# A change to a kernel

A Trainium2 kernel in Tile for eight cores. Each change is traced through the code before it is run; then its result is given, and at the end why.

## The inputs

From the reference program:

~~~python
D_MODEL = 2048
BATCH = 1
SEQ = 256
DEPTH = 1
CHUNK = 64
NORM_EPS = 1e-6
RWKV_HEAD_DIM = 64
RWKV_HEADS = D_MODEL // RWKV_HEAD_DIM
RWKV_DECAY_LORA = 96
RWKV_AAA_LORA = 96
RWKV_GATE_LORA = 256
RWKV_GN_EPS = 64e-5
GDN_HEAD_DIM = 128
GDN_HEADS = D_MODEL // GDN_HEAD_DIM
GDN_CONV = 4
D_FF = -(-8 * D_MODEL // (3 * 256)) * 256
RWKV_SPLITS = (D_MODEL, D_MODEL, D_MODEL, RWKV_DECAY_LORA, RWKV_AAA_LORA, RWKV_GATE_LORA)
RWKV_COLS = sum(RWKV_SPLITS)
IN_SPLITS = (RWKV_COLS, 3 * D_MODEL, D_MODEL, GDN_HEADS, GDN_HEADS, D_MODEL, D_MODEL)
IN_COLS = sum(IN_SPLITS)
kernel_name = 'hybrid_rwkv7_gdn_sandwich_block'
_drawn_inputs = setup_float32
def setup_float32(seed: int = 0) -> dict:
    key = jax.random.key(0)
    ks = jax.random.split(key, 26)
    L, D = DEPTH, D_MODEL
    nrm = lambda kk, shape, s: s * jax.random.normal(kk, shape, jnp.float32)
    gain = lambda kk, shape: 1.0 + nrm(kk, shape, 0.05)
    dt = jnp.exp(jax.random.uniform(ks[21], (L, GDN_HEADS), jnp.float32, math.log(1e-3), math.log(1e-1)))
    return {
        'x': nrm(ks[0], (BATCH, SEQ, D), 1.0),
        'norm_mix_pre': gain(ks[1], (L, D)),
        'norm_mix_post': gain(ks[2], (L, D)),
        'norm_ffn_pre': gain(ks[3], (L, D)),
        'norm_ffn_post': gain(ks[4], (L, D)),
        'w_in': nrm(ks[5], (L, D, IN_COLS), D ** -0.5),
        'rwkv_mix': jax.random.uniform(ks[6], (L, RWKV_COLS), jnp.float32),
        'rwkv_w0': jnp.linspace(-5.0, 1.0, D, dtype=jnp.float32)[None, :] + nrm(ks[7], (L, D), 0.1),
        'rwkv_w2': nrm(ks[8], (L, RWKV_DECAY_LORA, D), 0.1 * RWKV_DECAY_LORA ** -0.5),
        'rwkv_a0': nrm(ks[9], (L, D), 0.1),
        'rwkv_a2': nrm(ks[10], (L, RWKV_AAA_LORA, D), 0.1 * RWKV_AAA_LORA ** -0.5),
        'rwkv_g2': nrm(ks[11], (L, RWKV_GATE_LORA, D), RWKV_GATE_LORA ** -0.5),
        'rwkv_k_k': 0.85 + nrm(ks[12], (L, D), 0.05),
        'rwkv_k_a': gain(ks[13], (L, D)),
        'rwkv_r_k': nrm(ks[14], (L, RWKV_HEADS, RWKV_HEAD_DIM), 0.1),
        'rwkv_ln_w': gain(ks[15], (L, D)),
        'rwkv_ln_b': nrm(ks[16], (L, D), 0.02),
        'gdn_conv_w': nrm(ks[17], (L, GDN_CONV, 3 * D), GDN_CONV ** -0.5),
        'gdn_a_log': jnp.log(jax.random.uniform(ks[18], (L, GDN_HEADS), jnp.float32, 1.0, 16.0)),
        'gdn_dt_bias': dt + jnp.log(-jnp.expm1(-dt)),
        'gdn_norm_w': gain(ks[19], (L, GDN_HEAD_DIM)),
        'w_out': nrm(ks[20], (L, D, D), D ** -0.5),
        'ffn_w_gate': nrm(ks[22], (L, D, D_FF), D ** -0.5),
        'ffn_w_up': nrm(ks[23], (L, D, D_FF), D ** -0.5),
        'ffn_w_down': nrm(ks[24], (L, D_FF, D), D_FF ** -0.5),
    }
def setup_float32(seed=0):
    import zlib
    import numpy as np
    out = dict(_drawn_inputs(seed))
    spreads = {}
    factors = {'rwkv_w2': 8.0, 'rwkv_k_k': 4.411, 'rwkv_ln_b': 5.102}
    for name, (base, spread) in spreads.items():
        noise = np.random.default_rng([zlib.crc32(name.encode()), seed]).standard_normal(out[name].shape)
        drawn = base * np.exp(spread * noise) if base else spread * noise
        out[name] = jnp.asarray(drawn.astype(out[name].dtype))
    for name, factor in factors.items():
        out[name] = (out[name] * factor).astype(out[name].dtype)
    return out
def setup_inputs():
    return {k: jnp.asarray(v).astype(jnp.bfloat16) for k, v in setup_float32(0).items()}
~~~

## The kernel

This version passes the check below. Parts that the changes do not touch are left out, as marked.

~~~python
import numpy as np
import ml_dtypes
import concourse.bass as bass
from concourse import mybir
from concourse.kernels.custom_comms import mesh
BF = mybir.dt.bfloat16
F32 = mybir.dt.float32
U16 = mybir.dt.uint16
A = mybir.ActivationFunctionType
M = mybir.AluOpType
AXL = mybir.AxisListType
G8 = [list(range(8))]
AX = ("core_a", "core_b", "hbm")
D = 2048
KC = 16
CDEC = -0.5 * float(np.exp(-0.5))
def input_shard_spec():
    s = {}
    for n in ["rwkv_w0", "rwkv_a0", "rwkv_k_k", "rwkv_k_a", "rwkv_ln_w", "rwkv_ln_b",
              "gdn_a_log", "gdn_dt_bias", "norm_mix_post", "norm_ffn_post"]:
        s[n] = (None, AX)
    s["rwkv_r_k"] = (None, AX, None)
    for n in ["rwkv_w2", "rwkv_a2", "rwkv_g2", "w_out", "ffn_w_gate", "ffn_w_up", "ffn_w_down"]:
        s[n] = (None, None, AX)
    return s
# ... lines 26 to 45 left out
def kernel(tc, ins, outs):
    nc = tc.nc
    V, S, P, T = nc.vector, nc.scalar, nc.gpsimd, nc.tensor
    SP = nc.sync
# ... lines 50 to 53 left out
    with ExitStack() as es:
# ... lines 55 to 61 left out
        def proj_ps():
            return pj.tile([128, 512], F32, name="proj", tag="proj")
        def sc_ps(t=None):
            if t is None:
                t = "AB"[sc_ps.n % 2]
                sc_ps.n += 1
            return ps.tile([128, 512], F32, name="sc" + t, tag="sc" + t)
        sc_ps.n = 0
        def tr_ps():
            return pt.tile([128, 1024], BF, name="tr", tag="tr")
        def sm_ps():
            return pm.tile([128, 512], F32, name="sm", tag="sm")
        es_early = ExitStack()
        erl = es_early.enter_context(tc.sbuf_pool(name="early", bufs=1, side="right"))
        def eb(shape, dt, name, tag=None):
            return erl.tile(shape, dt, name=name, tag=tag or name)
        es_rec = ExitStack()
        cur = [es_rec.enter_context(tc.sbuf_pool(name="rec", bufs=1))]
        def sb(shape, dt, name, tag=None, bufs=None):
            return cur[0].tile(shape, dt, name=name, tag=tag or name, bufs=bufs)
        def fl(ap):
            n = len(ap.shape)
            if n == 3:
                return ap.rearrange("p a b -> p (a b)")
            if n == 4:
                return ap.rearrange("p a b c -> p (a b c)")
            return ap
        def run(*gens):
            gens = list(gens)
            while gens:
                for g in list(gens):
                    try:
                        next(g)
                    except StopIteration:
                        gens.remove(g)
        st_ = {}
        BG = []
        def pump(n=1):
            for _ in range(n):
                for g in list(BG):
                    if next(g, StopIteration) is StopIteration:
                        BG.remove(g)
        def chain(*gens):
            for g in gens:
                yield from g
# ... lines 107 to 109 left out
        mk = cp.tile([128, len(names), 128], BF, name="mk")
        idt = cp.tile([128, 128], BF, name="idt")
        ident = idt[:]
        x_tm = sb([128, 2, 2048], BF, "x_tm", tag="xm")
        rowsA = cp.tile([16, 128], BF, name="rowsA")
        neghalf = cp.tile([128, 16], F32, name="neghalf")
        epst = cp.tile([128, 1], F32, name="epst")
        ones1 = cp.tile([128, 1], BF, name="ones1")
        mf = cp.tile([128, 2, 128], F32, name="mf")
        rowsB = cp.tile([10, 128], BF, name="rowsB")
        rowm = cp.tile([1, 448], BF, name="rowm")
        mix3 = cp.tile([3, 256], BF, name="mix3")
        vec = cp.tile([128, 20], F32, name="vec")
        MK = {n: mk[:, i, :] for i, n in enumerate(names)}
        identf, trif = mf[:, 0, :], mf[:, 1, :]
        wlo = wp.tile([128, KC, 60], BF, name="wlo")
        xn = sb([128, KC, 256], BF, "xn")
        xss = sb([128, 2], F32, "xss")
        vecA = cp.tile([128, 16], F32, name="vecA")
        rowsC = cp.tile([21, 128], BF, name="rowsC")
        agb = cp.tile([128, 2, 2], BF, name="agb")
        cvr = cp.tile([4, 3, 256], BF, name="cvr")
# ... lines 132 to 134 left out
        rst = cp.tile([128, 4, 128], BF, name="rst")
        pq = eb([128, 3, 2, 259], BF, "pq")
        w13 = kp.tile([128, 3, 256], BF, name="w13")
        xt0 = kp.tile([128, 2048], BF, name="xt0")
        xo = kp.tile([128, 2, 256], BF, name="xo")
        RZ = [sb([128, 5, 4, 128], BF, "RZ%d" % g) for g in range(2)]
        def wtile(name):
            wtile.n += 1
            return wp.tile([128, KC, 256], BF, name=name, tag="w%d" % ((wtile.n - 1) % 7))
        wtile.n = 0
        def wload(name, c0, w=None):
            if w is None:
                w = wtile(name)
            SP.dma_start(out=w[:], in_=w_in[:, :, bass.ds(pid_s * 256 + c0, 256)])
            return w
        def rsq(src, n, scale, eps, name, dt=F32):
            t = sb([128, n], F32, name + "_t")
            V.tensor_scalar(t[:], src, scale, eps, M.mult, M.add)
            r = sb([128, n], dt, name + "_r")
            P.tensor_tensor(r[:], t[:], neghalf[:, 0:n], M.pow)
            return r
        def rsqA(src, n, scale, eps, name):
            t = sb([128, n], F32, name + "_t")
            S.activation(t[:], src, A.Sqrt, scale=scale, bias=eps)
            r = sb([128, n], F32, name + "_r")
            V.reciprocal(r[:], t[:])
            return r
# ... lines 162 to 164 left out
        with tc.manual_schedule():
# ... lines 166 to 171 left out
            actw = cp.tile([128, 1], F32, name="actw")
# ... lines 173 to 212 left out
            tps = [tr_ps(), pj.tile([128, 1024], BF, name="xtp", tag="proj"), pj.tile([128, 1024], BF, name="xtp", tag="proj"),
                   ps.tile([128, 1024], BF, name="xtp", tag="scA")]
# ... lines 215 to 246 left out
            MM = sb([128, 2, 4, 2, 2, 128], BF, "MM", tag="xm")
            MKT = MM[:, 0]
            MBT = MM[:, 1]
# ... lines 250 to 258 left out
        def proj_g(res, w, c0=0, m0=128, m1=128, c1=128, step=8):
            pp = proj_ps()
            res.append(pp)
            n = 0
            for m, (c, w_) in enumerate(((c0, m0), (c1, m1))):
                for k in range(KC):
                    T.matmul(pp[0:w_, m * 256:(m + 1) * 256], w[:, k, c:c + w_], xn[:, k, :], start=k == 0, stop=k == KC - 1)
                    n += 1
                    if n % step == 0:
                        yield
        def proj(w, c0=0, m0=128, m1=128, c1=128):
            res = []
            for _ in proj_g(res, w, c0, m0, m1, c1):
                pump()
            return res[0]
        def shiftmix(out, src, np_, mc, oc):
            S.activation(out[0:np_, :], src[0:np_, :], A.Identity, scale=oc[0:np_])
            V.scalar_tensor_tensor(out[0:np_, 1:256], src[0:np_, 0:255], mc[0:np_], out[0:np_, 1:256], M.mult, M.add)
        def shiftmix2(dst, src, i0, di):
            for j in range(2):
                S.activation(dst[:, j, :], src[:, j * 256:(j + 1) * 256], A.Identity, scale=omm[:, i0 + di * j:i0 + di * j + 1])
            for j in range(2):
                V.scalar_tensor_tensor(dst[:, j, 1:256], src[:, j * 256:j * 256 + 255], vec[:, i0 + di * j:i0 + di * j + 1], dst[:, j, 1:256], M.mult, M.add)
        def col(i, src=None):
            return (src or vec)[:, i:i + 1]
        es_lo.close()
        hwall = [kp.tile([128, 8, 256], BF, name="hwall%d" % c) for c in range(2)]
        mall = [kp.tile([128, 8, 256], BF, name="mall%d" % c) for c in range(2)]
        ssa = [kp.tile([128, 8, 1], F32, name="ssa%d" % c) for c in range(2)]
        ss2a = [kp.tile([128, 8, 1], F32, name="ss2a%d" % c) for c in range(2)]
# ... lines 289 to 291 left out
        def ag(dst, src, cc=cc, sems=sems_a):
            s_ = sems.pop(0)
            cc.remote_dma_broadcast_einops(dst, src, remote_sem=s_, repeat="R p f -> S p R f")
            cc.wait_inc(s_, 16, acquire=[dst])
        wk = wload("wk", 2048, wk_)
        w2a2 = wp.tile([96, 2, 256], BF, name="w2a2")
# ... lines 298 to 301 left out
        g2 = wp.tile([128, 2, 256], BF, name="g2")
        SP.dma_start(out=g2[:], in_=ins["rwkv_g2"][0].rearrange("(k p) c -> p k c", p=128))
        wz = wload("wz", 6592 + 6144)
        wga = wload("wga", 14816)
        wgb = wload("wgb", 14816 + 2048)
        be = sb([128, 2, 2], F32, "be")
        S.activation(be[:], ba[:, :, 0:2], A.Tanh, scale=0.5)
# ... lines 309 to 330 left out
        cvw = cp.tile([128, 24], F32, name="cvw")
        V.tensor_copy(cvw[:], trc[:, 0:24])
        dg = kp.tile([128, 24, 128], BF, name="dg", tag="dgx")
        def gproj(g, w):
            res = []
            yield from proj_g(res, w)
            S.activation(pq[:, g, :, 3:259], res[0][:].rearrange("p (h t) -> p h t", h=2), A.Identity)
            for i in range(g * 8, g * 8 + 8):
                V.tensor_scalar(dg[:, i, :], ident, cvw[:, i:i + 1], None, M.mult)
        def conv(g, nm):
            cps = sc_ps()
            for h in range(2):
                for tap in range(4):
                    T.matmul(cps[:, h * 256:(h + 1) * 256], dg[:, (g * 2 + h) * 4 + tap, :], pq[:, g, h, tap:tap + 256], start=tap == 0, stop=tap == 3)
            t_ = sb([128, 512], BF, "tsil", bufs=2)
            S.activation(t_[:], cps[:], A.Tanh, scale=0.5)
            s2 = eb([128, 2, 256], BF, "s2" + nm)
            V.scalar_tensor_tensor(fl(s2[:]), t_[:], 1.0, cps[:], M.add, M.mult)
            return s2
        run(gproj(1, wgk))
        k2 = conv(1, "k")
        run(gproj(0, wgq))
        q2 = conv(0, "q")
        trb = tr_ps()
# ... lines 355 to 364 left out
        omm = cp.tile([128, 20], F32, name="omm")
        V.tensor_scalar(omm[:], vec[:], -1.0, 1.0, M.mult, M.add)
        hv = cp.tile([128, 4], F32, name="hv")
        V.tensor_scalar(hv[:], vec[:, 0:4], 0.5, None, M.mult)
        nvec = cp.tile([128, 10], F32, name="nvec")
        V.tensor_scalar(nvec[:], vec[:, 0:10], -1.0, None, M.mult)
        blkrk = cp.tile([128, 2, 128], BF, name="blkrk")
# ... lines 372 to 417 left out
        S.activation(scl[:], scl[:], A.Exp, scale=CDEC)
        run(gproj(2, wgv))
        v2 = conv(2, "v")
        qh = sb([128, 2, 256], BF, "qh")
# ... lines 422 to 426 left out
        QK = sb([128, 4, 128], BF, "QK")
        Xb = sb([128, 4, 128], BF, "Xb")
        Kd = sb([128, 2, 128], BF, "Kd")
        def gdn_scores():
# ... lines 431 to 445 left out
            GB = sc_ps()
# ... lines 447 to 452 left out
            V.tensor_scalar(ngc[:], gc[:], -1.0, None, M.mult)
            dTi = st_["dTi"] = sb([128, 4, 128], BF, "dTi")
            for q in range(4):
                S.activation(dTi[:, q, :], GB[:, q * 128:(q + 1) * 128], A.Exp, bias=ngc[:, q:q + 1])
# ... lines 457 to 482 left out
            NT = sb([128, 4, 128], BF, "NT")
# ... lines 484 to 493 left out
        def gdn_tok():
            pqk = sc_ps()
            for c in range(2):
                for h in range(2):
                    q = c * 2 + h
                    cs = slice(c * 128, (c + 1) * 128)
                    T.matmul(pqk[:, q * 128:(q + 1) * 128], kh[:, h, cs], qh[:, h, cs], start=True, stop=True)
            dTi = st_["dTi"]
            V.tensor_tensor(fl(QK[:]), pqk[:], fl(dTi[:]), M.mult)
            yield
# ... lines 504 to 515 left out
        def levels(g):
            tg = "A" if g == 0 else "B"
            gs = slice(g * 4, g * 4 + 4)
            Tc, Yc = T0[:, gs, :], Y0[:, gs, :]
            for li, b in enumerate((2, 4, 8, 16, 32)):
                def half(ap, w):
                    return ap.rearrange("p (n w b) -> p n w b", w=2, b=b)[:, :, w, :]
                def half4(ap, w):
                    return ap.rearrange("p q (n w b) -> p q n w b", w=2, b=b)[:, :, :, w, :]
                def ps4(t):
                    return t[:, 0:256].rearrange("p (q n b) -> p q n b", q=4, b=b)
                R = RZ[g % 2][:, li]
                p1 = sc_ps(tg)
                for q in range(4):
                    T.matmul(p1[:, q * 64:(q + 1) * 64], Nn[:, g * 4 + q, :], half(Yc[:, q, :], 1), start=True, stop=True)
                V.copy_predicated(half4(R, 1), half(MK["u%d" % b], 1).unsqueeze(1).to_broadcast([128, 4, 64 // b, b]).bitcast(U16), ps4(p1))
                yield
                p3 = sc_ps(tg)
                for q in range(4):
                    T.matmul(p3[:, q * 64:(q + 1) * 64], Tc[:, q, :], half(R[:, q, :], 1), start=True, stop=True)
                p2 = sc_ps(tg)
                for q in range(4):
                    T.matmul(p2[:, q * 64:(q + 1) * 64], R[:, q, :], half(Tc[:, q, :], 0), start=True, stop=True)
                S.activation(half4(Yc, 1), ps4(p3), A.Identity)
                if g < 2:
                    S.activation(half4(Tc, 0), ps4(p2), A.Identity)
                else:
                    V.tensor_copy(half4(Tc, 0), ps4(p2))
                if g == 2:
                    P.tensor_copy(R, ident.unsqueeze(1).to_broadcast([128, 4, 128]))
                yield
            p1 = sc_ps(tg)
            for q in range(4):
                T.matmul(p1[0:64, q * 64:(q + 1) * 64], Nn[64:128, g * 4 + q, 0:64], Yc[64:128, q, 64:128], start=True, stop=True)
            R6 = sb([64, 4, 64], BF, "R6%d" % g)
            S.activation(fl(R6[:]), p1[0:64, 0:256], A.Identity)
            yield
            p3 = sc_ps(tg)
            for q in range(4):
                T.matmul(p3[0:64, q * 64:(q + 1) * 64], Tc[0:64, q, 0:64], R6[:, q, :], start=True, stop=True)
            V.tensor_copy(Yc[0:64, :, 64:128], p3[0:64, 0:256].rearrange("p (q t) -> p q t", q=4))
            yield
        run(gdn_scores())
        BG += [levels(2), gdn_tok()]
        pk = proj(wk)
        k_ = sb([128, 2, 256], BF, "k_")
# ... lines 562 to 570 left out
            S.activation(sqk[:, j, :], k_[:, j, :], A.Square, scale=col(KK + j))
        sm1 = sm_ps()
        for tt in range(2):
            for j in range(2):
                o = (tt * 2 + j) * 2
                T.matmul(sm1[:, o:o + 2], sqk[:, j, tt * 128:(tt + 1) * 128], MK["hind"][:, 0:2], start=True, stop=True)
        rn = rsq(sm1[:, 0:8], 8, 1.0, 1e-6, "rn", BF)
        rne = sb([128, 8, 64], BF, "rne")
        V.tensor_copy(rne[:], rn[:].unsqueeze(2).to_broadcast([128, 8, 64]))
        trc = tr_ps()
        T.transpose(trc[:, 0:21], rowsC[:], idt[0:21, 0:21])
        vecC = cp.tile([128, 21], F32, name="vecC")
        S.activation(vecC[:], trc[:, 0:21], A.Identity)
        LNW, LNB, GNW = 0, 2, 20
        wff = vecC[:, 4:20]
        rnb = sc_ps()
        for tt in range(2):
            for j in range(2):
                o = (tt * 2 + j) * 2
                T.matmul(rnb[:, (j * 2 + tt) * 128:(j * 2 + tt + 1) * 128], fl(rne[:, o:o + 2, :]), ident,
                         start=True, stop=True)
        kkh = sb([128, 4, 128], BF, "kkh")
        V.tensor_tensor(fl(kkh[:]), fl(kk_[:]), rnb[:], M.mult)
        RA = sb([128, 2, 2, 2, 128], BF, "RA")
        r4 = r_[:].rearrange("p j (c t) -> p (j c) t", c=2)
        RAv = RA[:].rearrange("p j c w t -> p (j c) w t")
        V.tensor_tensor(RAv[:, :, 1, :], kkh[:], ep[:, :, 0:128], M.mult)
        Bt_ = sb([128, 2, 2, 128], BF, "Bt_")
        Bv = Bt_[:].rearrange("p j c t -> p (j c) t")
        V.tensor_tensor(Bv, an[:].rearrange("p j (c t) -> p (j c) t", c=2), kkh[:], M.mult)
        V.tensor_tensor(Bv, Bv, em[:], M.mult)
        V.tensor_tensor(RAv[:, :, 0, :], r4, ep[:, :, 1:129], M.mult)
        kf = sb([128, 2, 256], BF, "kf")
        for j in range(2):
            S.activation(kf[:, j, :], an[:, j, :], A.Identity, scale=col(KA + j, nvec), bias=col(KA + j, omm))
        V.tensor_tensor(kf[:], kf[:], k_[:], M.mult)
        Kt_ = sb([128, 2, 2, 128], BF, "Kt_")
        V.tensor_tensor(Kt_[:].rearrange("p j c t -> p (j c) t"), kf[:].rearrange("p j (c t) -> p (j c) t", c=2), em[:], M.mult)
        q1 = sb([128, 2, 256], BF, "q1")
        V.tensor_tensor(q1[:], r_[:], kf[:], M.mult)
        pump(2)
        def mask_bc(i, n):
            return mk[:, i, :].unsqueeze(1).to_broadcast([128, n, 128]).bitcast(U16)
        iLE, iGT, iL1, iU1 = (names.index(n_) for n_ in ("le", "gt", "l1", "u1"))
        def hsel(t, c, h2):
            return t[:, c * 4:c * 4 + 4, :].rearrange("p (j h) t -> p h j t", h=2)[:, h2]
        def scores(c, tg):
            for h2 in range(2):
                hp = slice(h2 * 64, h2 * 64 + 64)
                pn = sc_ps(tg)
                for j in range(2):
                    T.matmul(pn[:, j * 128:(j + 1) * 128], RA[hp, j, c, 1, :], Bt_[hp, j, c, :], start=True, stop=True)
                pb = sc_ps(tg)
                for j in range(2):
                    T.matmul(pb[:, j * 256:(j + 1) * 256], Bt_[hp, j, c, :], RA[hp, j, c, :, :].rearrange("p w t -> p (w t)"), start=True, stop=True)
                yield
                pn4 = pn[:, 0:256].rearrange("p (j t) -> p j t", j=2)
                V.copy_predicated(hsel(Nn, c, h2), mask_bc(iGT, 2), pn4)
                V.copy_predicated(hsel(T0, c, h2), mask_bc(iL1, 2), pn4)
                pb4 = pb[:].rearrange("p (j w t) -> p j w t", j=2, w=2)
                V.copy_predicated(hsel(Y0, c, h2), mask_bc(iU1, 2), pb4[:, :, 1, :])
                V.copy_predicated(MBT[:, :, c, 0, :].rearrange("p (j h) t -> p h j t", h=2)[:, h2], mask_bc(iLE, 2), pb4[:, :, 0, :])
        def scores_k(c, tg):
            for h2 in range(2):
                hp = slice(h2 * 64, h2 * 64 + 64)
                pkk = sc_ps(tg)
                for j in range(2):
                    T.matmul(pkk[:, j * 256:(j + 1) * 256], Kt_[hp, j, c, :], RA[hp, j, c, :, :].rearrange("p w t -> p (w t)"), start=True, stop=True)
                yield
                for j in range(2):
                    V.copy_predicated(MKT[:, j * 2 + h2, c, :, :].rearrange("p w t -> p (w t)"), mk[:, iLE:iLE + 2, :].rearrange("p w t -> p (w t)").bitcast(U16),
                                      pkk[:, j * 256:(j + 1) * 256])
        def vside():
            res = []
            yield from proj_g(res, wv)
            pv = res[0]
            v_ = sb([128, 2, 256], BF, "v_")
            shiftmix2(v_, pv[:], MIX + 2, 3)
            tv = tr_ps()
            for c in range(2):
                for j in range(2):
                    T.transpose(tv[:, (c * 2 + j) * 128:(c * 2 + j + 1) * 128], v_[:, j, c * 128:(c + 1) * 128], ident)
            Vt = st_["Vt"] = sb([128, 2, 256], BF, "Vt")
            S.activation(fl(Vt[:]), tv[:, 0:512], A.Identity)
            yield
            tk = tr_ps()
            for i, t_ in enumerate((Kt_, Bt_)):
                for j in range(2):
                    T.transpose(tk[:, (i * 2 + j) * 128:(i * 2 + j + 1) * 128], t_[:, j, 0, :], ident)
            KBt = st_["KBt"] = sb([128, 2, 256], BF, "KBt")
            S.activation(fl(KBt[:]), tk[:, 0:512], A.Identity)
            yield
            bo = sc_ps("B")
            for j in range(2):
                T.matmul(bo[:, j * 256:(j + 1) * 256], blkrk[:, j, :], q1[:, j, :], start=True, stop=True)
            bv = st_["bv"] = sb([128, 512], BF, "bv")
            V.tensor_tensor(bv[:], bo[:], fl(v_[:]), M.mult)
            for j in range(2):
                S.activation(bv[:, j * 256:(j + 1) * 256], bv[:, j * 256:(j + 1) * 256], A.Identity, bias=col(LNB + j, vecC))
            ogp = sc_ps("B")
            for j in range(2):
                for k in range(2):
                    T.matmul(ogp[:, j * 256:(j + 1) * 256], g2[:, k, j * 128:(j + 1) * 128], sg[:, k, :], start=k == 0, stop=k == 1)
            og = st_["og"] = sb([128, 2, 256], BF, "og")
            S.activation(fl(og[:]), ogp[:], A.Identity)
        ya = sb([128, 2, 256], BF, "ya")
        S0p = sb([128, 2, 128], BF, "S0p")
        z2 = sb([128, 2, 256], BF, "z2")
        def gate_g(w, nm, dst, c):
            pp = proj_ps()
            for m in range(2):
                for k in range(KC):
                    T.matmul(pp[:, m * 128:(m + 1) * 128], w[:, k, m * 128:(m + 1) * 128], xn[:, k, c * 128:(c + 1) * 128], start=k == 0, stop=k == KC - 1)
                    if k % 8 == 7 and (m, k) != (1, KC - 1):
                        yield
            t_ = sb([128, 2, 128], BF, "tg" + nm, tag="tsil", bufs=2)
            S.activation(fl(t_[:]), pp[:, 0:256], A.Tanh, scale=0.5)
            cs = slice(c * 128, (c + 1) * 128)
            src = pp[:, 0:256].rearrange("p (j t) -> p j t", j=2) if nm == "z" else dst[:, :, cs]
            V.scalar_tensor_tensor(dst[:, :, cs], t_[:], 1.0, src, M.add, M.mult)
            yield
        def gate(w, nm, dst, c):
            run(gate_g(w, nm, dst, c))
        def rw_x(c):
            xp = sc_ps("A")
            for j in range(2):
                if c == 1:
                    T.matmul(xp[:, j * 128:(j + 1) * 128], RA[:, j, 1, 1, :], S0p[:, j, :], start=True, stop=False, skip_group_check=True)
                for h2 in range(2):
                    h = j * 2 + h2
                    T.matmul(xp[:, h * 64:(h + 1) * 64], MKT[:, h, c, 1, :], Vt[:, c, h * 64:(h + 1) * 64], start=c == 0, stop=True, skip_group_check=True)
            Xs = st_["Xs%d" % c] = sb([128, 256], BF, "Xs", bufs=2)
            S.activation(Xs[:], xp[:, 0:256], A.Identity)
            yield
        def rw_out(c):
            Xs = st_["Xs%d" % c]
            tg = "AB"[c]
            up = sc_ps(tg)
            yp = sc_ps(tg)
            for j in range(2):
                if c == 1:
                    T.matmul(yp[:, j * 128:(j + 1) * 128], RA[:, j, 1, 0, :], S0p[:, j, :], start=j == 0, stop=False, skip_group_check=True)
                for h2 in range(2):
                    h = j * 2 + h2
                    hs = slice(h * 64, (h + 1) * 64)
                    T.matmul(yp[:, hs], MKT[:, h, c, 0, :], Vt[:, c, hs], start=c == 0 and h == 0, stop=False, skip_group_check=True)
            for h in range(4):
                T.matmul(up[:, h * 64:(h + 1) * 64], Y0[:, c * 4 + h, :], Xs[:, h * 64:(h + 1) * 64], start=True, stop=True)
            U_ = sb([128, 256], BF, "U_", bufs=2)
            S.activation(U_[:], up[:, 0:256], A.Identity)
            yield
            for h in range(4):
                hs = slice(h * 64, (h + 1) * 64)
                T.matmul(yp[:, hs], MBT[:, h, c, 0, :], U_[:, hs], start=False, stop=True, skip_group_check=True)
            bs = sb([128, 4, 6], F32, "bs", bufs=2)
            st = sb([128, 4, 2], F32, "st", bufs=2)
            for h in range(4):
                V.bn_stats(bs[:, h, :], yp[:, h * 64:(h + 1) * 64])
            for h in range(4):
                V.bn_aggr(st[:, h, :], bs[:, h, :])
            rs = rsq(st[:, :, 1], 4, 1.0, 64e-5, "gn%d" % c)
            yc = sb([128, 4, 64], F32, "yc")
            V.tensor_tensor(yc[:], yp[:, 0:256].rearrange("p (h t) -> p h t", h=4), st[:, :, 0:1].to_broadcast([128, 4, 64]), M.subtract)
            if c == 0:
                sps = sc_ps(tg)
                for j in range(2):
                    js = slice(j * 128, (j + 1) * 128)
                    T.matmul(sps[:, js], KBt[:, 0, js], Vt[:, 0, js], start=True, stop=False)
                    T.matmul(sps[:, js], KBt[:, 1, js], U_[:, js], start=False, stop=True)
                for j in range(2):
                    V.scalar_tensor_tensor(S0p[:, j, :], sps[:, j * 128:(j + 1) * 128], scl[:, j:j + 1], MK["blk"], M.mult, M.mult)
            yield
            yn = sb([128, 4, 64], BF, "yn", bufs=2)
            V.tensor_tensor(yn[:], yc[:], rs[:].unsqueeze(2).to_broadcast([128, 4, 64]), M.mult)
            yield
            ty = tr_ps()
            for j in range(2):
                T.transpose(ty[:, j * 128:(j + 1) * 128], fl(yn[:])[:, j * 128:(j + 1) * 128], ident)
            cs = slice(c * 128, (c + 1) * 128)
            V.tensor_tensor(ya[:, :, cs], ty[:, 0:256].rearrange("p (j t) -> p j t", j=2), og[:, :, cs], M.mult)
            V.tensor_tensor(mx[:, c], ya[:, :, cs], yb[:, :, cs], M.add)
            yield
        Sg = sb([128, 2, 128], BF, "Sg")
        mx = kp.tile([128, 2, 2, 128], BF, name="mx")
        hgn = cp.tile([128, 1], F32, name="hgn")
        V.tensor_scalar(hgn[:], vecC[:, GNW:GNW + 1], 0.5, None, M.mult)
        yb = sb([128, 2, 256], BF, "yb")
        def gd_out(c):
            if c == 0:
                Xc = Xb[:, 0:2, :]
            else:
                wps = sc_ps("BA"[c])
                for h in range(2):
                    T.matmul(wps[:, h * 128:(h + 1) * 128], kh[:, h, 128:256], Sg[:, h, :], start=True, stop=True)
                for h in range(2):
                    T.matmul(wps[:, 256 + h * 128:256 + (h + 1) * 128], qh[:, h, 128:256], Sg[:, h, :], start=True, stop=True)
                X1 = sb([128, 2, 128], BF, "X1")
                for h in range(2):
                    V.scalar_tensor_tensor(X1[:, h, :], wps[:, h * 128:(h + 1) * 128], nbeg[:, h:h + 1], Xb[:, 2 + h, :], M.mult, M.add)
                o1b = sb([128, 2, 128], F32, "o1b")
                for h in range(2):
                    S.activation(o1b[:, h, :], wps[:, 256 + h * 128:256 + (h + 1) * 128], A.Identity, scale=egc[:, 2 + h:3 + h])
                Xc = X1[:]
                yield
            up = sc_ps("BA"[c])
            for h in range(2):
                T.matmul(up[:, h * 128:(h + 1) * 128], Y0[:, 8 + c * 2 + h, :], Xc[:, h, :], start=True, stop=True)
            Ug = sb([128, 2, 128], BF, "Ug", bufs=2)
            V.tensor_copy(fl(Ug[:]), up[:, 0:256])
            yield
            if c == 0:
                sgp = sc_ps("BA"[c])
                for h in range(2):
                    T.matmul(sgp[:, h * 128:(h + 1) * 128], Kd[:, h, :], Ug[:, h, :], start=True, stop=True)
                S.activation(fl(Sg[:]), sgp[:, 0:256], A.Identity)
            op = sc_ps("BA"[c])
            for h in range(2):
                T.matmul(op[:, h * 128:(h + 1) * 128], QK[:, c * 2 + h, :], Ug[:, h, :], start=True, stop=True)
            O = sb([128, 2, 128], F32, "O", bufs=2)
            if c == 0:
                V.tensor_copy(fl(O[:]), op[:, 0:256])
            else:
                V.tensor_tensor(fl(O[:]), op[:, 0:256], fl(o1b[:]), M.add)
            oss = sb([128, 2], F32, "oss", bufs=2)
            jk = sb([128, 128], BF, "jk")
            for h in range(2):
                S.activation(jk[:], O[:, h, :], A.Square, accum_out=oss[:, h:h + 1])
            yield
            ro = rsq(oss[:], 2, 1.0 / 128, 1e-6, "ro%d" % c)
            yield
            On = sb([128, 2, 128], BF, "On", bufs=2)
            for h in range(2):
                V.tensor_scalar(On[:, h, :], O[:, h, :], ro[:, h:h + 1], None, M.mult)
            yield
            to = tr_ps()
            for h in range(2):
                T.transpose(to[:, h * 128:(h + 1) * 128], On[:, h, :], ident)
            cs = slice(c * 128, (c + 1) * 128)
            S.activation(yb[:, :, cs], to[:, 0:256].rearrange("p (h t) -> p h t", h=2), A.Identity, scale=hgn[:])
            yield
        wo = wp.tile([128, KC, 256], BF, name="wo", tag="w2")
        SP.dma_start(out=wo[:], in_=ins["w_out"][0].rearrange("(k p) c -> p k c", p=128))
        SP.dma_start(out=xt0[:], in_=ins["x"][0, 0:128, :])
        fg, fu = (ins[n_][0].rearrange("(k p) c -> p k c", p=128) for n_ in ("ffn_w_gate", "ffn_w_up"))
        def wslot(nm, i):
            return wp.tile([128, KC, 256], BF, name=nm, tag="w%d" % i)
        G0, U0, G1_ = wslot("G0", 3), wslot("U0", 4), wslot("G1", 5)
        SP.dma_start(out=G0[:], in_=fg[:, :, 0:256])
        SP.dma_start(out=U0[:], in_=fu[:, :, 0:256])
        SP.dma_start(out=G1_[:], in_=fg[:, :, 256:512])
        def wsel(i, m, k):
            if i < 4:
                return ((G0, U0), (G1_, U1))[i // 2][m][:, k, i % 2 * 128:i % 2 * 128 + 128]
            return (W4 if i == 4 else W5)[:, k, m * 128:(m + 1) * 128]
        fd = ins["ffn_w_down"][0].rearrange("(r q) c -> r q c", r=8)
        def fold(c):
            cs = slice(c * 128, (c + 1) * 128)
            bvc = bv[:].rearrange("p (j t) -> p j t", j=2)[:, :, cs]
            V.tensor_tensor(bvc, bvc, og[:, :, cs], M.mult)
            for j in range(2):
                S.activation(og[:, j, cs], og[:, j, cs], A.Identity, scale=col(LNW + j, vecC))
            V.tensor_tensor(yb[:, :, cs], yb[:, :, cs], z2[:, :, cs], M.mult)
            V.tensor_tensor(yb[:, :, cs], yb[:, :, cs], bvc, M.add)
            yield
        ywb = kp.tile([128, 256], BF, name="ywb")
        htm = kp.tile([128, 2, 256], F32, name="htm")
        jk2 = kp.tile([128, 256], BF, name="jk2")
        def wout(c):
            yop = proj_ps()
            for k in range(KC):
                T.matmul(yop[:, 0:256], mall[c][:, k // 2, (k % 2) * 128:(k % 2 + 1) * 128], wo[:, k, :], start=k == 0, stop=k == KC - 1)
                if k % 4 == 3 and k < KC - 1:
                    yield
            ssl = kp.tile([128, 1], F32, name="ssl%d" % c)
            S.activation(jk2[:], yop[:, 0:256], A.Square, accum_out=ssl[:])
            ag(ssa[c][:], ssl[:])
            if c == 0:
                V.tensor_tensor(ywb[:], yop[:, 0:256], w13[:, 0, :], M.mult)
                ag(hwall[0][:], ywb[:])
            V.tensor_tensor(htm[:, c, :], yop[:, 0:256], w13[:, 0, :], M.mult)
            yield
        def send_mx(c):
            ag(mall[c][:], fl(mx[:, c]))
        run(scores(0, "A"), *BG)
        BG.clear()
        es_early.close()
        late = es.enter_context(tc.sbuf_pool(name="late", bufs=1, side="right", reuse_waits="tile"))
        U1 = late.tile([128, KC, 256], BF, name="U1")
        W4 = late.tile([128, KC, 256], BF, name="W4")
        W5 = late.tile([128, KC, 128], BF, name="W5")
        SP.dma_start(out=U1[:], in_=fu[:, :, 256:512])
        SP.dma_start(out=W4[:, :, 0:128], in_=fg[:, :, 512:640])
        SP.dma_start(out=W4[:, :, 128:256], in_=fu[:, :, 512:640])
        SP.dma_start(out=W5[:, :, 0:64], in_=fg[:, :, 640:704])
        SP.dma_start(out=W5[:, :, 64:128], in_=fu[:, :, 640:704])
        run(levels(0))
        run(vside(), scores_k(0, "B"))
        Vt, KBt, bv, og = (st_[n] for n in ("Vt", "KBt", "bv", "og"))
        run(rw_x(0))
        gate(wz, "z", z2, 0)
        run(gd_out(0))
        gate(wga, "a", og, 0)
        gate(wgb, "b", z2, 0)
        run(fold(0))
        run(rw_out(0))
        gate(wz, "z", z2, 1)
        hx0 = kp.tile([128, KC, 128], BF, name="hx0", tag="dgx")
        dra = kp.tile([128, 128], BF, name="dra")
        def total(src, nm, eps):
            t_ = sb([128, 1], F32, nm)
            V.tensor_reduce(t_[:], src[:].rearrange("p r t -> p t r"), AXL.X, M.add)
            if eps is None:
                return rsqA(t_[:], 1, 1.0 / D, epst[:, 0:1], nm + "r")
            return rsq(t_[:], 1, 1.0 / D, eps, nm + "r")
        def bcast(r):
            bp = sm_ps()
            T.matmul(bp[:, 0:128], r[:, 0:1].to_broadcast([128, 128]), identf, start=True, stop=True)
            return bp
        ra = [None, None]
        def h_mm(b):
            hp = sc_ps("A")
            for kk in range(4):
                k = b * 4 + kk
                T.matmul(hp[:, kk * 128:(kk + 1) * 128], xt0[:, k * 128:(k + 1) * 128], ident, start=True, stop=False)
                T.matmul(hp[:, kk * 128:(kk + 1) * 128], hwall[0][:, k // 2, (k % 2) * 128:(k % 2 + 1) * 128], dra[:], start=False, stop=True)
            if b % 2 == 0:
                V.tensor_tensor(hx0[:, b * 4:b * 4 + 4, :], hp[:].rearrange("p (k t) -> p k t", k=4),
                                wff[:, b * 4:b * 4 + 4].unsqueeze(2).to_broadcast([128, 4, 128]), M.mult)
            else:
                for kk in range(4):
                    S.activation(hx0[:, b * 4 + kk, :], hp[:, kk * 128:(kk + 1) * 128], A.Identity, scale=wff[:, b * 4 + kk:b * 4 + kk + 1])
        def resid(c):
            V.scalar_tensor_tensor(htm[:, c, :], htm[:, c, :], ra[c][:, 0:1], xo[:, c, :], M.mult, M.add)
            s2 = sb([128, 1], F32, "s2_%d" % c)
            S.activation(jk2[:], htm[:, c, :], A.Square, accum_out=s2[:, 0:1])
            ag(ss2a[c][:], s2[:])
        def hsend1():
            V.tensor_tensor(hwt[:], htm[:, 1, :], w13[:, 2, :], M.mult)
            th_ = tr_ps()
            for j in range(2):
                T.transpose(th_[:, j * 128:(j + 1) * 128], hwt[:, j * 128:(j + 1) * 128], ident)
            V.tensor_copy(fl(hw1[:]), th_[:, 0:256])
            ag(hwall[1][:], fl(hw1[:]))
        def ffn_h0():
            fp = st_["fp1"] = proj_ps()
            h_mm(0)
            for b in range(4):
                if b < 3:
                    h_mm(b + 1)
                if b == 1:
                    resid(0)
                for k in range(b * 4, b * 4 + 4):
                    for ii in range(2):
                        for m in range(2):
                            T.matmul(fp[:, (ii * 2 + m) * 128:(ii * 2 + m + 1) * 128], (G0, U0)[m][:, k, ii * 128:(ii + 1) * 128], hx0[:, k, :],
                                     start=k == 0 and ii == 0 and m == 0, stop=k == KC - 1, skip_group_check=True)
                    if k % 2 == 1:
                        yield
        rbb = [kp.tile([128, 128], F32, name="rbb%d" % c) for c in range(2)]
        def norm2(c):
            r2 = total(ss2a[c], "rb%d" % c, 1e-6)
            bp = bcast(r2)
            V.tensor_copy(rbb[c][:], bp[:, 0:128])
        def ffn_mm(c, i0, i1, fp, o=0):
            for ii, i in enumerate(range(i0, i1), o):
                for m in range(2 if i < 5 else 1):
                    for k in range(KC):
                        T.matmul(fp[:, (ii * 2 + m) * 128:(ii * 2 + m + 1) * 128], wsel(i, m, k),
                                 hx0[:, k, :] if c == 0 else hwall[1][:, k // 2, (k % 2) * 128:(k % 2 + 1) * 128],
                                 start=k == 0, stop=k == KC - 1)
                        if k % 8 == 7:
                            yield
        E_ = mybir.EngineType
        with tc.manual_schedule(engines={E_.PE, E_.DVE, E_.Activation, E_.Pool}):
            send_mx(0)
            side = chain(scores(1, "B"), levels(1), rw_out(1))
            side2 = chain(gd_out(1), scores_k(1, "A"), rw_x(1), fold(1))
            def both(g, *sides, n=None):
                while n is None or n > 0:
                    if next(g, side) is side:
                        return
                    for s_ in sides:
                        next(s_, None)
                    n = n and n - 1
            both(gate_g(wga, "a", og, 1), side)
            w0_ = wout(0)
            both(w0_, n=2)
            next(side)
            both(w0_)
            gb = gate_g(wgb, "b", z2, 1)
            both(gb, side, side2, n=1)
            ra[0] = total(ssa[0], "ra0", 4e-6)
            V.tensor_scalar(dra[:], ident, ra[0][:, 0:1], None, M.mult)
            both(gb, side, side2)
            both(ffn_h0(), side, side2)
            fp2 = proj_ps()
            t2 = ffn_mm(0, 2, 3, fp2)
            both(t2, side, side2, n=2)
            norm2(0)
            both(t2, side, side2)
            both(ffn_mm(0, 3, 4, fp2, 1), side, side2)
            run(side2)
            run(side)
            send_mx(1)
        fp1 = st_["fp1"]
        es_rec.close()
        cur[0] = es.enter_context(tc.sbuf_pool(name="post", bufs=1, reuse_waits="tile"))
        ss3a = [sb([128, 8, 1], F32, "ss3a%d" % c) for c in range(2)]
        hpc = [sb([128, 8, 4, 128], BF, "hpc%d" % c) for c in range(2)]
        hpd = [sb([128, 8, 2, 128], BF, "hpd%d" % c) for c in range(2)]
        oall = [sb([128, 8, 256], BF, "oall%d" % c) for c in range(2)]
        hw1 = sb([128, 2, 128], BF, "hw1")
        hwt = sb([128, 256], BF, "hwt")
        hid = [sb([128, 6, 128], BF, "hid%d" % c) for c in range(2)]
        wdA = sb([128, 8, 4, 256], BF, "wdA")
        wdB = sb([128, 8, 2, 256], BF, "wdB")
        def ffn_act(c, i0, i1, fp):
            gu = sb([128, 2, 2, 128], BF, "gu", bufs=2)
            gth = sb([128, 2, 128], BF, "gth", bufs=2)
            nf = min(i1, 5) - i0
            V.tensor_tensor(gu[:, 0:nf], fp[:, 0:nf * 256].rearrange("p (i m t) -> p i m t", m=2, t=128),
                            rbb[c][:].unsqueeze(1).unsqueeze(1).to_broadcast([128, nf, 2, 128]), M.mult)
            if i1 == 6:
                o = nf * 256
                V.tensor_tensor(gu[0:64, 1, 0, :], fp[0:64, o:o + 128], rbb[c][0:64, :], M.mult)
                V.tensor_tensor(gu[0:64, 1, 1, :], fp[64:128, o:o + 128], rbb[c][64:128, :], M.mult)
            def act(pp_, a, b):
                S.activation(gth[0:pp_, a:b], gu[0:pp_, a:b, 0, :], A.Tanh, scale=0.5)
                V.scalar_tensor_tensor(gth[0:pp_, a:b], gth[0:pp_, a:b], 1.0, gu[0:pp_, a:b, 0, :], M.add, M.mult)
                V.tensor_tensor(hid[c][0:pp_, i0 + a:i0 + b, :], gth[0:pp_, a:b], gu[0:pp_, a:b, 1, :], M.mult)
            act(128, 0, nf)
            if i1 == 6:
                act(64, 1, 2)
        def down_mm(c):
            dp = sc_ps()
            seq = [(r, i) for i in range(5) for r in range(8)] + [(r, 5) for r in range(8)]
            for n_, (r, i) in enumerate(seq):
                np_ = 128 if i < 5 else 64
                hh, wd_, ii = (hpc[c], wdA, i) if i < 4 else (hpd[c], wdB, i - 4)
                T.matmul(dp[:, 0:256], hh[0:np_, r, ii, :], wd_[0:np_, r, ii, :], start=n_ == 0, stop=n_ == len(seq) - 1)
            return dp
        def down_ss(c, dp):
            s3 = sb([128, 1], F32, "s3_%d" % c)
            S.activation(jk2[:], dp[:, 0:256], A.Square, accum_out=s3[:, 0:1])
            ag(ss3a[c][:], s3[:], cc2, sems_b)
        def fin(c, dp):
            r3 = total(ss3a[c], "r3%d" % c, None)
            ot = sb([128, 256], F32, "ot%d" % c)
            oo = sb([128, 256], BF, "oo%d" % c)
            V.scalar_tensor_tensor(ot[:], dp[:, 0:256], r3[:, 0:1], w13[:, 1, :], M.mult, M.mult)
            V.tensor_tensor(oo[:], ot[:], htm[:, c, :], M.add)
            ag(oall[c][:], oo[:], cc2, sems_b)
            SP.dma_start(out=outs[0][0, c * 128:(c + 1) * 128, :].rearrange("p (r c) -> p r c", r=8), in_=oall[c][:])
        def hsend(c, part):
            if part == 0:
                ag(hpc[c][:].rearrange("p r i t -> p r (i t)"), fl(hid[c][:, 0:4, :]), cc2, sems_b)
            else:
                ag(hpd[c][:].rearrange("p r i t -> p r (i t)"), fl(hid[c][:, 4:6, :]), cc2, sems_b)
        with tc.manual_schedule(engines={E_.PE, E_.DVE, E_.Activation, E_.Pool}):
            for c in range(2):
                V.memset(hid[c][64:128, 5, :], 0.0)
            ffn_act(0, 0, 2, fp1)
            run(wout(1))
            ra[1] = total(ssa[1], "ra1", 4e-6)
            resid(1)
            fp3 = proj_ps()
            run(ffn_mm(0, 4, 5, fp3))
            hsend1()
            P.memset(wdA[0:1, :, 0, 0:1], 0.0)
            P.memset(wdB[0:1, 0, :, 0:1], 0.0)
            ffn_act(0, 2, 4, fp2)
            es_cc.close()
            sh = [t[:] for l in (ss3a, hpc, hpd, oall) for t in l]
            with tc.collective(replica_groups=G8, shared_outs=sh, sems=8) as cc2:
                sems_b = list(cc2.sems)
                for r in range(8):
                    SP.dma_start(out=wdA[:, r, :, :], in_=fd[r, 0:512, :].rearrange("(i p) c -> p i c", p=128))
                SP.dma_start(out=wdB[:, :, 0, :], in_=fd[:, 512:640, :].rearrange("r p c -> p r c"))
                SP.dma_start(out=wdB[0:64, :, 1, :], in_=fd[:, 640:704, :].rearrange("r p c -> p r c"))
                run(ffn_mm(0, 5, 6, fp3, 1))
                hsend(0, 0)
                fp1 = proj_ps()
                run(ffn_mm(1, 0, 2, fp1))
                ffn_act(0, 4, 6, fp3)
                hsend(0, 1)
                norm2(1)
                fp2 = proj_ps()
                run(ffn_mm(1, 2, 4, fp2))
                ffn_act(1, 0, 2, fp1)
                fp3 = proj_ps()
                run(ffn_mm(1, 4, 6, fp3))
                ffn_act(1, 2, 4, fp2)
                hsend(1, 0)
                d0 = down_mm(0)
                ffn_act(1, 4, 6, fp3)
                hsend(1, 1)
                down_ss(0, d0)
                d1 = down_mm(1)
                fin(0, d0)
                down_ss(1, d1)
                fin(1, d1)
~~~

## The check

Each version is built for the chip and then run in the instruction-level simulator with its race detector on. The run must end, and the outputs must be finite and agree with the reference within bounds. A version can fail by a data race, a semaphore race, a deadlock, NaN or inf, wrong values, a read of memory that it has not written, or a refusal by the build. The simulator fills memory that was never written with NaN and refuses most reads of bytes that still belong to an earlier tile. Tile gives a tile its slot at its first write; tiles of one tag take their slots in the order in which the code first writes them, while other ready work may be reordered; a deadlock over slots is found when the kernel is built. The race detector takes semaphore waits and drains, with what follows from them, as order. Queue order serves between TensorE's matmuls and transposes, except in the row-tile case below; on another engine it does not order a compute instruction's write after an earlier compute instruction's read, whatever the distance. It also counts as data races, when nothing orders them, two engines on one PSUM bank and 32-partition quadrant, reads included; two matmuls from different row tiles of one tiling mode into one bank and quadrant; and two Pool instructions in which different Q7 cores both read or both write the same 16 partitions, the cores being counted from each operand's start partition. A wait on an engine's compute instruction covers its earlier compute instructions. Most reads of SBUF or PSUM bytes last written under another tensor's name are refused, padding included.

## Change 1, to the kernel above

~~~diff
--- before.py
+++ after.py
@@ -873,7 +873,9 @@
         gate(wgb, "b", z2, 0)
         run(fold(0))
         run(rw_out(0))
-        gate(wz, "z", z2, 1)
+        side = chain(scores(1, "B"), levels(1), rw_out(1))
+        for _ in range(6):
+            next(side)
         hx0 = kp.tile([128, KC, 128], BF, name="hx0", tag="dgx")
         dra = kp.tile([128, 128], BF, name="dra")
         def total(src, nm, eps):
@@ -912,13 +914,14 @@
             V.tensor_copy(fl(hw1[:]), th_[:, 0:256])
             ag(hwall[1][:], fl(hw1[:]))
         def ffn_h0():
+            h_mm(0)
+            h_mm(1)
+            resid(0)
+            yield
             fp = st_["fp1"] = proj_ps()
-            h_mm(0)
             for b in range(4):
-                if b < 3:
+                if b in (1, 2):
                     h_mm(b + 1)
-                if b == 1:
-                    resid(0)
                 for k in range(b * 4, b * 4 + 4):
                     for ii in range(2):
                         for m in range(2):
@@ -943,8 +946,7 @@
         E_ = mybir.EngineType
         with tc.manual_schedule(engines={E_.PE, E_.DVE, E_.Activation, E_.Pool}):
             send_mx(0)
-            side = chain(scores(1, "B"), levels(1), rw_out(1))
-            side2 = chain(gd_out(1), scores_k(1, "A"), rw_x(1), fold(1))
+            side2 = chain(scores_k(1, "A"), rw_x(1), gd_out(1), fold(1))
             def both(g, *sides, n=None):
                 while n is None or n > 0:
                     if next(g, side) is side:
@@ -952,20 +954,26 @@
                     for s_ in sides:
                         next(s_, None)
                     n = n and n - 1
-            both(gate_g(wga, "a", og, 1), side)
+            both(gate_g(wz, "z", z2, 1), side)
             w0_ = wout(0)
-            both(w0_, n=2)
-            next(side)
+            both(w0_, side2, n=1)
+            both(w0_, side, n=1)
+            both(w0_, side2, n=1)
             both(w0_)
-            gb = gate_g(wgb, "b", z2, 1)
-            both(gb, side, side2, n=1)
+            ga = gate_g(wga, "a", og, 1)
+            both(ga, side, side2, n=1)
             ra[0] = total(ssa[0], "ra0", 4e-6)
             V.tensor_scalar(dra[:], ident, ra[0][:, 0:1], None, M.mult)
+            both(ga, side, side2)
+            gb = gate_g(wgb, "b", z2, 1)
+            both(gb, side, side2, n=2)
+            fh = ffn_h0()
+            both(fh, side, side2, n=1)
             both(gb, side, side2)
-            both(ffn_h0(), side, side2)
+            both(fh, side, side2)
             fp2 = proj_ps()
             t2 = ffn_mm(0, 2, 3, fp2)
-            both(t2, side, side2, n=2)
+            both(t2, side, side2, n=1)
             norm2(0)
             both(t2, side, side2)
             both(ffn_mm(0, 3, 4, fp2, 1), side, side2)
~~~

### Trace

1. The hunks, in order.
 - (a) `gate(wz, "z", z2, 1)` leaves the automatic region. `side = chain(scores(1, "B"), levels(1), rw_out(1))` is created there instead and advanced six times. Touched: `Nn`, `T0`, `Y0` for c=1, `MBT`, `RZ[1]`, PSUM tag scB.
 - (b) `ffn_h0` does `h_mm(0)`, `h_mm(1)`, `resid(0)`, yields, and only then takes its `proj` bank. `h_mm(2)` and `h_mm(3)` follow at b = 1 and 2. Tags: scA, proj.
 - (c) `side2` becomes `scores_k(1)`, `rw_x(1)`, `gd_out(1)`, `fold(1)`.
 - (d) The interleaving of `wz`, `wout(0)`, `wga`, `wgb`, `ffn_h0` and the side generators is rewritten. `norm2(0)` comes after one step of `t2` instead of two.

2. Yields per generator, since the interleaving fixes the traced order.
 - `scores` yields once per `h2`: 2. `levels` yields twice in each of five rounds, then twice more: 12. `rw_out` yields after `U_`, after the `yc`/`sps` part, after `yn`, and at the end: 4. So `side` has 18 yields. Its 15th `next` starts `rw_out(1)`; its 18th runs the section with `ty`, `ya` and `mx`.
 - `scores_k`: 2. `rw_x`: 1. `gd_out(1)` yields after `o1b`, `Ug`, `jk`, `ro`, `On` and the `yb` write: 6. `fold`: 1. So `side2` runs `rw_x(1)` in its 3rd `next`, writes `yb[:, :, 128:256]` in its 9th, and folds in its 10th.
 - `gate_g` yields at (0,7), (0,15), (1,7) and at the end: 4. `wout` yields at k = 3, 7, 11 and at the end: 4.

3. Hunk (a), the first trips. The six calls run both halves of `scores(1)` and rounds b=2 and b=4 of `levels(1)`. Is `MBT` or `Y0` for c=1 needed earlier by something else? `rw_out(0)` reads `Y0[:, c * 4 + h, :]` with c=0 and `MBT[:, h, 0, 0, :]`, disjoint slices. `RZ[1]` belongs to g=1 alone, because `RZ[g % 2]` gives `RZ[0]` to groups 0 and 2. `pn` and `pb` of tag B are live across a yield, but nothing else in those six calls takes a B tile. The lines that prepare `Nn`, `T0`, `Y0` and `RZ` are left out and not judged; these slices are the same ones as before.

4. Is the moved `wz` gate still ahead of its users? `both(gate_g(wz, "z", z2, 1), side)` completes before `gb` is created, and for "b" `src` is `dst[:, :, cs]`, so z2 for c=1 is set first. That closes it.

5. Hunk (b): could a PSUM slot cycle arise? The proj tiles come in the order wz, `yop`, wga, wgb, `fp1`, `fp2`. `fp` is taken at the second `next(fh)`, which happens only after `both(gb, side, side2)` has run `gb` out, so the gate bank has had its last reader by then. On scA, `pkk` is the side2 tile that lives across a yield. It is finished in side2's 3rd `next`, before the first `h_mm(0)`. Each `h_mm` reads its `hp` before it returns. No cycle shows in the printed lines; the bank counts of the pools are left out.

6. `dra` and `ra[0]` are written after the first step of `ga` and before `fh` is advanced, so `h_mm` and `resid(0)` have their inputs. `xt0` and `xo` are loaded outside the changed part.

7. Hunk (d), counted by hand. Each pass of `both` does `next(g, side)`, then the sides in argument order.
 - Start: side 6, side2 0.
 - wz gate, 4 passes: side 10.
 - `both(w0_, side2, n=1)`: side2 1. `both(w0_, side, n=1)`: side 11. `both(w0_, side2, n=1)`: side2 2. `both(w0_)`: neither.
 - `both(ga, side, side2, n=1)`: side 12, side2 3. This runs `rw_x(1)` and stores `st_["Xs1"]`.
 - The rest of `ga`, 3 passes: side 13, 14, 15; side2 4, 5, 6.
 - `both(gb, side, side2, n=2)`: side 16, 17; side2 7, 8.
 - `both(fh, side, side2, n=1)`: side 18, then side2 9.

8. Does `rw_out(1)` find `Xs1`? It starts at side 15, and the dictionary entry was made at side2 3. `MKT` for c=1 is also complete at side2 3. This is satisfied with room to spare.

9. Does the last section of `rw_out(1)` find `yb`? At side 18 it executes `V.tensor_tensor(mx[:, c], ya[:, :, cs], yb[:, :, cs], M.add)` with c=1, thus columns 128 to 255 of both heads of `yb`. The only writer creating those columns is `S.activation(yb[:, :, cs], to[:, 0:256]...` in `gd_out(1)`, which is side2's 9th `next`. In that very pass the loop `for s_ in sides` takes `side` first. The read is therefore traced before the write. `gd_out(0)` wrote columns 0 to 127 only, and `fold(0)` touched the same half.

10. Could the recorded dependencies still put the read after the write? Dependencies follow the traced accesses. At the time of the read no write to those bytes has been traced, so the later activation is ordered after it as a write after read. The region is also under `manual_schedule`, which names DVE and Activation among its engines.

11. The count is tested on the version before. There `side` stands at 9 and `side2` at 4 when `ffn_h0` starts with 8 yields. `rw_x(1)` is side2's 9th, in pass 5; `rw_out(1)` starts as side's 15th in pass 6; `fold(1)` is side2's 10th in pass 6; side's 18th comes only in the `t2` loop. The method gives a consistent order there, so the numbers in step 7 can be relied upon.

12. A second consequence: `fold(1)` is side2's 10th `next`, in the pass after the `mx` read. `ya` for c=1 thus uses `og` before the `LNW` scale, and `mx[:, 1]` would lack the gate and the `bv` term even if `yb` had been written. It would be wrong values, but it lies behind the unwritten read.

13. The rest of hunk (d): `norm2(0)` after one step of `t2` reads `ss2a[0]`, sent by `resid(0)` much earlier. `send_mx(1)` still follows `run(side)`. Neither adds a fault.

14. Weighing. On every schedule the addition into `mx[:, 1]` reads the half of `yb` that no instruction has written yet. The simulator holds NaN there or refuses the bytes as another tile's. The forecast is a failure by a read of unwritten memory; the missing fold ranks behind it.

Verdict before the run: it reads memory that it has not written, or goes out of bounds (chance of passing: 3 in 100).

### Result

The version read memory that it had not written, or went out of bounds.

~~~text
concourse.bass_interp.WorkerFailure: Worker process crashed during simulation: 1 (exit code 1), 2 (exit code 1), 3 (exit code 1), 4 (exit code 1), 5 (exit code 1), 6 (exit code 1), 7 (exit code 1), 8 (exit code 1)
Worker 1 raised RuntimeError: Attempt to read data for sbuf tensor yb_977 (id: 136) accessed memory that's uninitialized
(The other workers' errors are in this exception's `raised`, and on stderr.)
~~~

## Trying a fix

Step 9 found it: `yb_977`, uninitialized, is `yb`, read at side's 18th `next` before side2's 9th. A repair must order `yb`, fold, `mx`. Step 12's fold has another flaw: it follows `gb`'s third `next`, but the fourth writes `z2`; so `gb` must end before side2's 10th.

~~~diff
--- before.py
+++ after.py
@@ -969,7 +969,7 @@
             both(gb, side, side2, n=2)
             fh = ffn_h0()
-            both(fh, side, side2, n=1)
-            both(gb, side, side2)
-            both(fh, side, side2)
+            both(fh, side2, n=1)
+            both(gb)
+            both(fh, side2, side)
             fp2 = proj_ps()
             t2 = ffn_mm(0, 2, 3, fp2)
~~~

After `gb`'s two steps the counts are side 17, side2 8. The first `fh` step brings side2 to 9 and writes `yb`; `gb` finishes alone; the next pass runs fold at 10, then side 18. Thus `mx` reads finished `yb` and scaled `og`. No new PSUM tile lives across a yield, and `fp1` still follows `gb`. The remaining risk is a slot or semaphore effect in left-out lines that the first fault hid. Chance of passing: 85 in 100.

The patched version passed the check.

The run confirms that writing `yb`, folding and then adding into `mx` passes; it was not made on a chip. This cures the fault by the order of the steps alone. Against change 1 only two side steps move: `side`'s 18th from the first pass of `fh` to its second, and `side2`'s 10th from `gb`'s third pass to that same pass of `fh`. By the count, both generators had nothing left for `gb`'s fourth pass. The head start and the new `side2` order remain. The `both(gb)` hunk was not tested alone, so its `z2` flaw rests on the count. The printed code shows no further place to mend.

## Why change 1 failed

A dependency follows the traced accesses: a write that is traced after a read cannot be placed ahead of it. So the generator that first writes a slice must be stepped past that write before the other one reads.

In the first kernel `gd_out(1)` led `side2`: the write came at its 6th step, in the second pass of `ffn_h0`, and the read at `side`'s 18th, in the `t2` loop.

By the code, a chip would also be harmed: old bytes enter `mx[:, 1]` and go through `send_mx(1)` into the output (not run).

The trace in hindsight. The forecast was right, by the true cause. Steps 7 and 9 decided it and hold.

Step 3 is false in "nothing else in those six calls takes a B tile": `levels(1)` has `tg` "B" and takes `p1`, `p3` and `p2` in calls 3 to 6, after the `pb` copies are traced.

Step 6's word on `xo` rests on left-out lines; steps 3 and 5 say where theirs do. Step 12 found the late fold against `ya`, but not that it also precedes `gb`'s write of `z2`; step 4 looked at the `wz` gate only. The patched version puts both in order, and no run showed either apart. Its pass also settles step 5's slot question for its own order; for the failing version it is settled for the build only, as simulation was reached.

To carry over. When interleaved generators are reordered or one gets a head start, count their steps and check that each buffer's first write is traced before the read in the other generator, including who goes first within one pass.
